# Moving four of the 24 down-projection weight-sum sets into the mixer heads and re-pacing the other twenty over the up-projection loop

A Trainium2 kernel in raw Bass, reviewed for correctness before it was run.

## The reference

~~~python
import jax, jax.numpy as jnp
from jax import lax
import numpy as np
D_MODEL = 2048
BATCH = 1
SEQ = 256
DEPTH = 1
CHUNK = 64
D_MIX = D_MODEL
D_MLSTM = D_MIX // 2
MLSTM_HEADS = 4
MLSTM_HEAD_DIM = D_MLSTM // MLSTM_HEADS
D_LRU = D_MIX - D_MLSTM
LRU_BLOCKS = 8
LRU_BLOCK_DIM = D_LRU // LRU_BLOCKS
LRU_CONV = 4
LRU_C = 8.0
D_FF = 5632
FFN_CONV = 3
EPS = 1e-6
PROJ_COLS = 4 * D_MLSTM + 2 * MLSTM_HEADS + 2 * D_LRU
kernel_name = "hymba_mlstm_rglru_convffn"
def rmsnorm(x, g):
    xf = x.astype(jnp.float32)
    r = xf * lax.rsqrt(jnp.mean(xf * xf, axis=-1, keepdims=True) + EPS)
    return (r * g.astype(jnp.float32)).astype(x.dtype)
def causal_dwconv(x, w, b):
    K = w.shape[0]
    S = x.shape[1]
    xp = jnp.pad(x, ((0, 0), (K - 1, 0), (0, 0)))
    out = b + xp[:, 0:S, :] * w[0]
    for j in range(1, K):
        out = out + xp[:, j:j + S, :] * w[j]
    return out
def mlstm_chunkwise(q, k, v, i_pre, f_pre, head_g):
    B, S, H, dh = q.shape
    NC, L = S // CHUNK, CHUNK
    f32 = jnp.float32
    def to_chunks(t):
        t = t.astype(f32).reshape((B, NC, L, H) + t.shape[3:])
        return jnp.moveaxis(t, 3, 1)
    q = to_chunks(q) * (MLSTM_HEAD_DIM ** -0.5)
    k, v = to_chunks(k), to_chunks(v)
    ig = to_chunks(i_pre)
    logf = jax.nn.log_sigmoid(to_chunks(f_pre))
    b = jnp.cumsum(logf, axis=-1)
    b_tot = b[..., -1]
    w_end = b_tot[..., None] - b + ig
    m_loc = jnp.max(w_end, axis=-1)
    e_end = jnp.exp(w_end - m_loc[..., None])
    C_loc = jnp.einsum('bhcl,bhclk,bhclv->bhckv', e_end, k, v)
    n_loc = jnp.einsum('bhcl,bhclk->bhck', e_end, k)
    def step(carry, inp):
        C, n, m = carry
        bt, ml, Cl, nl = inp
        m_new = jnp.maximum(bt + m, ml)
        a = jnp.exp(bt + m - m_new)
        c = jnp.exp(ml - m_new)
        C_new = a[..., None, None] * C + c[..., None, None] * Cl
        n_new = a[..., None] * n + c[..., None] * nl
        return (C_new, n_new, m_new), (C, n, m)
    init = (jnp.zeros((B, H, dh, dh), f32), jnp.zeros((B, H, dh), f32), jnp.zeros((B, H), f32))
    xs = (jnp.moveaxis(b_tot, 2, 0), jnp.moveaxis(m_loc, 2, 0),
          jnp.moveaxis(C_loc, 2, 0), jnp.moveaxis(n_loc, 2, 0))
    _, (C_prev, n_prev, m_prev) = lax.scan(step, init, xs)
    C_prev = jnp.moveaxis(C_prev, 0, 2)
    n_prev = jnp.moveaxis(n_prev, 0, 2)
    m_prev = jnp.moveaxis(m_prev, 0, 2)
    causal = jnp.tril(jnp.ones((L, L), dtype=bool))
    D = b[..., :, None] - b[..., None, :] + ig[..., None, :]
    D = jnp.where(causal, D, -jnp.inf)
    m_inter = b + m_prev[..., None]
    m_t = jnp.maximum(m_inter, jnp.max(D, axis=-1))
    Wqk = jnp.einsum('bhctk,bhcsk->bhcts', q, k) * jnp.exp(D - m_t[..., None])
    e_inter = jnp.exp(m_inter - m_t)
    num = (jnp.einsum('bhcts,bhcsv->bhctv', Wqk, v)
           + e_inter[..., None] * jnp.einsum('bhctk,bhckv->bhctv', q, C_prev))
    den = jnp.sum(Wqk, axis=-1) + e_inter * jnp.einsum('bhctk,bhck->bhct', q, n_prev)
    h = num / jnp.maximum(jnp.abs(den), jnp.exp(-m_t))[..., None]
    h = h * lax.rsqrt(jnp.mean(h * h, axis=-1, keepdims=True) + EPS)
    h = h * head_g.astype(f32)[None, :, None, None, :]
    return jnp.moveaxis(h, 1, 3).reshape(B, S, H * dh)
def rglru(x_r, conv_w, conv_b, wa, ba, wx, bx, lam):
    B, S, _ = x_r.shape
    f32 = jnp.float32
    xc = causal_dwconv(x_r.astype(f32), conv_w.astype(f32), conv_b.astype(f32))
    xb = xc.reshape(B, S, LRU_BLOCKS, LRU_BLOCK_DIM)
    r = jax.nn.sigmoid(jnp.einsum('bsni,nij->bsnj', xb, wa.astype(f32)).reshape(B, S, D_LRU) + ba)
    i = jax.nn.sigmoid(jnp.einsum('bsni,nij->bsnj', xb, wx.astype(f32)).reshape(B, S, D_LRU) + bx)
    log_a = -LRU_C * r * jax.nn.softplus(-lam.astype(f32))
    a = jnp.exp(log_a)
    u = jnp.sqrt(-jnp.expm1(2.0 * log_a)) * (i * xc)
    def combine(e1, e2):
        a1, b1 = e1
        a2, b2 = e2
        return a1 * a2, a2 * b1 + b2
    _, h = lax.associative_scan(combine, (a, u), axis=1)
    return h
def setup_inputs(seed: int = 0) -> dict:
    key = jax.random.key(seed)
    ks = jax.random.split(key, 24)
    f32 = jnp.float32
    def nrm(k, shape, scale):
        return jax.random.normal(k, shape, f32) * scale
    x = jax.random.normal(ks[0], (BATCH, SEQ, D_MODEL), f32)
    norm_mix_g = 1.0 + nrm(ks[1], (DEPTH, D_MODEL), 0.02)
    w_in = nrm(ks[2], (DEPTH, D_MODEL, PROJ_COLS), D_MODEL ** -0.5)
    i_bias = nrm(ks[3], (DEPTH, MLSTM_HEADS), 0.1)
    f_bias = jnp.linspace(3.0, 6.0, MLSTM_HEADS, dtype=f32)[None, :] + nrm(ks[4], (DEPTH, MLSTM_HEADS), 0.1)
    b_gate_m = jnp.concatenate([i_bias, f_bias], axis=-1)
    mlstm_norm_g = 1.0 + nrm(ks[5], (DEPTH, MLSTM_HEADS, MLSTM_HEAD_DIM), 0.02)
    lru_conv_w = nrm(ks[6], (DEPTH, LRU_CONV, D_LRU), LRU_CONV ** -0.5)
    lru_conv_b = nrm(ks[7], (DEPTH, D_LRU), 0.01)
    lru_wa = nrm(ks[8], (DEPTH, LRU_BLOCKS, LRU_BLOCK_DIM, LRU_BLOCK_DIM), LRU_BLOCK_DIM ** -0.5)
    lru_ba = nrm(ks[9], (DEPTH, D_LRU), 0.01)
    lru_wx = nrm(ks[10], (DEPTH, LRU_BLOCKS, LRU_BLOCK_DIM, LRU_BLOCK_DIM), LRU_BLOCK_DIM ** -0.5)
    lru_bx = nrm(ks[11], (DEPTH, D_LRU), 0.01)
    u = jax.random.uniform(ks[12], (DEPTH, D_LRU), f32, 0.9, 0.999)
    a_base = u ** (1.0 / LRU_C)
    lru_lambda = jnp.log(a_base) - jnp.log1p(-a_base)
    w_out = nrm(ks[13], (DEPTH, D_MIX, D_MODEL), D_MIX ** -0.5)
    norm_ffn_g = 1.0 + nrm(ks[14], (DEPTH, D_MODEL), 0.02)
    w_up = nrm(ks[15], (DEPTH, D_MODEL, 2 * D_FF), D_MODEL ** -0.5)
    ffn_conv_w = nrm(ks[16], (DEPTH, FFN_CONV, D_FF), FFN_CONV ** -0.5)
    ffn_conv_b = nrm(ks[17], (DEPTH, D_FF), 0.01)
    w_down = nrm(ks[18], (DEPTH, D_FF, D_MODEL), D_FF ** -0.5)
    norm_final_g = 1.0 + nrm(ks[19], (D_MODEL,), 0.02)
    return {"x": x, "norm_mix_g": norm_mix_g, "w_in": w_in, "b_gate_m": b_gate_m,
            "mlstm_norm_g": mlstm_norm_g, "lru_conv_w": lru_conv_w, "lru_conv_b": lru_conv_b,
            "lru_wa": lru_wa, "lru_ba": lru_ba, "lru_wx": lru_wx, "lru_bx": lru_bx,
            "lru_lambda": lru_lambda, "w_out": w_out, "norm_ffn_g": norm_ffn_g, "w_up": w_up,
            "ffn_conv_w": ffn_conv_w, "ffn_conv_b": ffn_conv_b, "w_down": w_down,
            "norm_final_g": norm_final_g}
def reference(x, norm_mix_g, w_in, b_gate_m, mlstm_norm_g, lru_conv_w, lru_conv_b,
              lru_wa, lru_ba, lru_wx, lru_bx, lru_lambda, w_out, norm_ffn_g, w_up,
              ffn_conv_w, ffn_conv_b, w_down, norm_final_g):
    B, S, _ = x.shape
    H, dh = MLSTM_HEADS, MLSTM_HEAD_DIM
    split_at = [D_MLSTM, 2 * D_MLSTM, 3 * D_MLSTM, 4 * D_MLSTM,
                4 * D_MLSTM + 2 * H, 4 * D_MLSTM + 2 * H + D_LRU]
    for l in range(DEPTH):
        n1 = rmsnorm(x, norm_mix_g[l])
        proj = n1 @ w_in[l]
        q, k, v, o_pre, if_pre, x_r, g_r = jnp.split(proj, split_at, axis=-1)
        if_pre = if_pre.astype(jnp.float32) + b_gate_m[l].astype(jnp.float32)
        i_pre, f_pre = if_pre[..., :H], if_pre[..., H:]
        h_m = mlstm_chunkwise(q.reshape(B, S, H, dh), k.reshape(B, S, H, dh),
                              v.reshape(B, S, H, dh), i_pre, f_pre, mlstm_norm_g[l])
        h_m = jax.nn.sigmoid(o_pre.astype(jnp.float32)) * h_m
        h_r = rglru(x_r, lru_conv_w[l], lru_conv_b[l], lru_wa[l], lru_ba[l],
                    lru_wx[l], lru_bx[l], lru_lambda[l])
        h_r = h_r * jax.nn.gelu(g_r.astype(jnp.float32))
        mix = jnp.concatenate([h_m, h_r], axis=-1).astype(x.dtype)
        x = x + mix @ w_out[l]
        n2 = rmsnorm(x, norm_ffn_g[l])
        gate, up = jnp.split(n2 @ w_up[l], 2, axis=-1)
        gate = causal_dwconv(gate, ffn_conv_w[l], ffn_conv_b[l])
        x = x + (jax.nn.silu(gate) * up) @ w_down[l]
    return rmsnorm(x, norm_final_g)
_drawn_inputs = setup_inputs
def setup_inputs(seed=0):
    import zlib
    import numpy as np
    out = dict(_drawn_inputs(seed))
    spreads = {}
    factors = {'norm_mix_g': 3.001,
     'mlstm_norm_g': 18.877,
     'lru_conv_b': 3.18,
     'lru_ba': 39.115,
     'lru_bx': 29.799,
     'norm_ffn_g': 3.978,
     'ffn_conv_b': 24.074,
     'norm_final_g': 8.469}
    for name, (base, spread) in spreads.items():
        noise = np.random.default_rng([zlib.crc32(name.encode()), seed]).standard_normal(out[name].shape)
        drawn = base * np.exp(spread * noise) if base else spread * noise
        out[name] = __import__('jax').numpy.asarray(drawn.astype(out[name].dtype))
    for name, factor in factors.items():
        out[name] = (out[name] * factor).astype(out[name].dtype)
    return out
~~~

## The kernel before

This version passed the check below.

Parts that the change does not touch are left out, as marked.

~~~python
from contextlib import ExitStack
import concourse.bass as bass
from concourse import mybir
F32 = mybir.dt.float32
F32R = mybir.dt.float32r
ALU = mybir.AluOpType
ACT = mybir.ActivationFunctionType
P = 128
D = 2048
S = 256
KT = D // P
ROWS = S // P
H = 4
DH = 256
D_M = H * DH
D_L = D - D_M
LBLK = D_L // P
TAPS = 4
D_FF = 5632
FT = D_FF // P
FTAPS = 3
EPS = 1e-6
LRU_C = 8.0
RING = 4
CH = 4
COLS = 256
WROW = COLS + 4 * 4
HALF = CH * COLS
BANK = 512
MIX_GROUPS = 6
OUT_BODIES = KT // RING
UP_ITERS = D_FF // COLS
RUNS, RUN_PAIRS = 4, 3
PAIRS = RUNS * RUN_PAIRS
RUN_TILES = RING + 2 * RUN_PAIRS
RUN_ITERS = RUN_TILES // 2
PAIR_SLOTS = 4
RUN_SLOTS = RING + PAIR_SLOTS * RUN_PAIRS
ACT_SLOTS = FT + 2 * PAIRS
DOWN_BODIES = (FT - 2 * PAIRS) // RING
UP_UNITS = 2 * RING * (UP_ITERS - 1)
SUMS_AT = [1 + (UP_UNITS - 9) * t // (2 * PAIRS - 1) for t in range(2 * PAIRS)]
SUMS_STORE = 6
G_MIX = 0
G_OUT = G_MIX + H * MIX_GROUPS
G_UP = G_OUT + 2 * OUT_BODIES
G_DOWN = G_UP + 2 * UP_ITERS
G_END = G_DOWN + 2 * DOWN_BODIES
NOT_BANKED = 2 * OUT_BODIES
FREE_AT_START = 2
B11, B22, B21, T1, T3, T2, T4 = 0, 1, 2, 4, 5, 6, 7
PLAIN, SUMS = 3, 4
S_WEIGHTS = 8
A21, A11, A22, A12, S1, S3, S2, S4 = range(8)
A_COLS = 7 * P
S_PARTS, T_SUMS, S_STEPS, S_LOADS = 4, 3, 2, 32
S_BANKS = 4
BANK_A, BANK_C, BANK_D, BANK_E = range(S_BANKS)
PAR_GMIX = 0
PAR_GFFN = PAR_GMIX + KT
PAR_HEAD = PAR_GFFN + KT
PAR_LRU = PAR_HEAD + 2 * H
LRU_PAR = 8
PAR_FFN = PAR_LRU + LBLK * LRU_PAR
FFN_PAR = 4
PAR_GATE = PAR_FFN + FT * FFN_PAR
NPAR = PAR_GATE + 1
F_ROW = 32
C_ID, C_TRI = 0, P
NCONST = 2 * P
SSQ, BASE, STD, C_EPS, RSTD, WARM, C_TINY, SSQ_LAST = 0, 4, 6, 8, 10, 12, 13, 14
PIECES = [[(0, HALF), (HALF, D)], [(0, HALF), (HALF, HALF + BANK), (HALF + BANK, D)]]
Y_PIECES = [(0, COLS), (COLS, HALF), (HALF, HALF + COLS), (HALF + COLS, D)]
X_PIECES = [[(0, BANK), (BANK, D)], [(0, BANK), (BANK, BANK + 768), (BANK + 768, D)]]
WARM_UP, KEEP_WARM = 6, 2
TINY = 1e-34
FLOOR_LN = 47.0
# ... lines 78 to 85 left out
def hybrid_block(nc, x, w_in, w_out, w_up, w_down, wa, wx, gate_w, par_in, const_in, gfin_in, out):
    with ExitStack() as ctx:
        def sem(name):
            return ctx.enter_context(nc.semaphore(name))
        def sb(name, shape, dt=F32, where=ctx):
            return where.enter_context(nc.sbuf_tensor(name, shape, dt))
# ... lines 92 to 165 left out
        sums_dram = nc.dram_tensor("sums", [RUNS * 2 * RUN_PAIRS, P, SUMS * BANK], F32, kind="Internal").ap()
        rows_dram = nc.dram_tensor("rows", [H, S], F32, kind="Internal").ap()
        ps = ctx.enter_context(nc.psum_tensor("ps", [P, 8, BANK], F32))
        B_SC, B_R, B_PV, B_DEN = 4, 5, 6, 7
        H_DEN, H_EPS, H_SSQ, H_STD, H_RSTD = range(5)
        B_I = B_SC
# ... lines 172 to 214 left out
        E2 = Steps(pe_step, E1.end(H), "row0_0 " + early + "row0_1 row1_1 " + late + "rB")
        A2 = Steps(act_step, A1.end(H), "warm sq0_0 sq1_0 " + early + "sq0_1 sq1_1 sq1_2 " + late + "std0 std1")
        V2 = Steps(dve_step, V1.end(H), "out0_0 out1_0 " + early + "base out0_1 out1_1 out1_2 base1 fpad " + late + rows)
        A3 = Steps(act_step, A2.end(), "silu")
        V3 = Steps(dve_step, V2.end(), "fr c0_0 c1_0 c0_1 c1_1 c0_2 c1_2 act")
        L3 = Steps(pool_step, L1.end(H), "fs_r")
        ED = Steps(pe_step, E2.end(), "row0_0 row0_1 row1_1")
        A4 = Steps(act_step, A3.end(UP_ITERS), "copy0 warm sq0_0 sq1_0 copy1 sq0_1 std0 y0_0 y0_1 sq1_1 sq1_2 std1 y1_0 y1_1")
        of_pairs = " ".join(f"{name}{{0}}" for name in ("xa", "u", "xu", "z", "xz", "xd")) + " "
        V4 = Steps(dve_step, V3.end(UP_ITERS), of_pairs.format(0) + "out0_0 out1_0 " + of_pairs.format(1) + "base out0_1 rstd0 y0_2 y0_3 out1_1 out1_2 base1 rstd1 y1_2 y1_3")
        L4 = Steps(pool_step, L3.end(UP_ITERS), "xg0 xg1")
        def at_start(run):
            return isinstance(run, int) and run == 0
        def place_of(i):
            return i % 2
        def nth_there(half, run, i):
            return (run + half * RUNS) * ((RUN_PAIRS + 1 - place_of(i)) // 2) + i // 2
        def nth_pair(half, run, i):
            return run * RUN_PAIRS + (half * PAIRS + i)
        raw_flat = raw[:].rearrange("p s n -> p (s n)")
        pair_raw = s_raw[:], raw_flat
        pair_w = s_w[:], w[:].rearrange("p s c a n -> p (s c a n)").rearrange("p (m a n) -> p m a n", m=S_WEIGHTS, a=2)
        pair_act = s_act[:], aT[:].rearrange("p s a n -> p (s a n)").rearrange("p (a n) -> p a n", a=2)
        def pair_source(run, i):
            first = run * RUN_SLOTS + (RING + PAIR_SLOTS * i)
            return act[:, bass.ds(first, PAIR_SLOTS), :].rearrange("p k n -> p (k n)")[:, P:P + A_COLS]
        def first_place(k):
            bank = (4, 5, 6, 2)[k] if k < CH else (7, 3, 4, 5, 6, 7)[k // 2 - 2]
            return ps[:, bank, 0:S] if k < CH else ps[:, bank, k % 2 * S:(k % 2 + 1) * S]
        def last_in_bank(k):
            return k if k < CH else k | 1
        def freed(n):
            return n + (1 + FREE_AT_START)
        def after(eng, steps, name, i=0):
            eng.wait_ge(steps.sem, steps.after(name, i))
# ... lines 250 to 259 left out
        def _(sp):
            x_rows = x.rearrange("a (r p) d -> p (a r) d", p=P)
            def load_x(first, last, landed):
                sp.dma_start(xres[:, :, first:last], x_rows[:, :, first:last]).then_inc(landed, 16)
            def load_first(s, c, landed):
                sp.dma_start(raw[:, s, c * COLS:c * COLS + BANK].rearrange("p (c n) -> p c n", c=CH // 2),
                             in_v[s, :, c:c + CH // 2, COL_V:COL_V + COLS]).then_inc(landed, 16)
            def load(group, s, src, dst):
                sp.wait_ge(lo_ready, group * RING + s + 1)
                sp.dma_start(dst, src).then_inc(raw_landed[s], 16)
            in_v = w_in.rearrange("(s c p) n -> s p c n", c=CH, p=P)
            up_v = w_up.rearrange("(s c p) n -> s p c n", c=CH, p=P)
            def load_group(group, view, col, behind=None):
                for s in range(RING):
                    load(group, s, view[s, :, :, bass.ds(col, COLS)],
                         raw[:, s, :].rearrange("p (c n) -> p c n", c=CH))
                    if behind:
                        behind(s)
            def load_body(group, weights, first, half, pair_before=None):
                rows = weights.rearrange("(k p) n -> p k n", p=P)
                for s in range(RING):
                    src, dst = rows[:, bass.ds(first + s, 1), half * HALF:(half + 1) * HALF], raw[:, s, :].rearrange("p (b n) -> p b n", b=1)
                    if pair_before is None:
                        load(group, s, src, dst)
                    else:
                        sp.wait_ge(s_lo_ready, pair_before * S_PARTS + (1 if s < 2 else S_PARTS))
                        sp.dma_start(dst, src).then_inc(raw_landed[s], 16)
            down_rows = w_down.rearrange("(k p) n -> k p n", p=P)
            def load_for_sums(t, row):
                run, q = divmod(t, 2 * RUN_PAIRS)
                half, i = divmod(q, RUN_PAIRS)
                k = run * RUN_TILES + (RING + 2 * i) + row
                if t:
                    sp.wait_ge(t_summed, T_SUMS * (t - 1) + (T_SUMS if row else 1))
                sp.dma_start(s_raw[:, row * HALF:(row + 1) * HALF], down_rows[k, :, half * HALF:(half + 1) * HALF]).then_inc(t_raw_landed, 16)
            def store_sums(t, part):
                sp.wait_ge(t_summed, T_SUMS * t + (T_SUMS if part else 1))
                sp.dma_start(sums_dram[t, :, part * HALF:(part + 1) * HALF], s_raw[:, (2 + part) * HALF:(3 + part) * HALF]).then_inc(t_stored, 16)
            def load_pair(half, run, i):
                place, p = place_of(i), nth_pair(half, run, i)
                cols = half * HALF
                k = run * RUN_TILES + (RING + 2 * i)
                dst = pair_raw[place]
                upper = down_rows[bass.ds(k, 1), :, cols + BANK:cols + HALF].rearrange("k p n -> p (k n)")
                lower = down_rows[bass.ds(k + 1, 1), :, cols:cols + HALF].rearrange("k p n -> p (k n)")
                sums = sums_dram[bass.ds(run * (2 * RUN_PAIRS) + (half * RUN_PAIRS + i), 1)].rearrange("t p n -> p (t n)")
                if i == 1:
                    g = run + (G_DOWN + half * DOWN_BODIES)
                    sp.wait_ge(lo_ready, g * RING + (RING + 2))
                elif i:
                    sp.wait_ge(s_lo_ready, p * S_PARTS + (1 - 2 * S_PARTS))
                elif half or not at_start(run):
                    sp.wait_ge(s_lo_ready, p * S_PARTS + (1 - S_PARTS))
                sp.dma_start(dst[:, 0:BANK], upper).then_inc(plain_landed[place], 16)
                sp.dma_start(dst[:, BANK:BANK + HALF], lower).then_inc(plain_landed[place], 16)
                if i == 1:
                    sp.wait_ge(lo_ready, g * RING + 2 * RING)
                elif i:
                    sp.wait_ge(s_lo_ready, p * S_PARTS - S_PARTS)
                elif half or not at_start(run):
                    sp.wait_ge(s_lo_ready, p * S_PARTS)
                sp.dma_start(dst[:, 2 * HALF:4 * HALF], sums).then_inc(sums_landed[place], 16)
            COL_Q, COL_K, COL_V, COL_O, COL_XR, COL_GR = 0, D_M, 2 * D_M, 3 * D_M, 4 * D_M + 2 * H, 4 * D_M + 2 * H + D_L
            wa_v = wa.rearrange("(i b) k j -> i k b j", b=2)
            wx_v = wx.rearrange("(i b) k j -> i k b j", b=2)
            def load_head(i, last):
                g0 = i * MIX_GROUPS + 3
                for g, col in enumerate((COL_O, COL_XR, COL_GR)):
                    load_group(g0 + g, in_v, i * COLS + col)
                    if g == 0:
                        sp.wait_ge(pe_step, E1.after("lru", i - 1))
                        for n, view in enumerate((wa_v, wx_v)):
                            sp.dma_start(lru_w[:, :, n, :], view[bass.ds(i, 1)].rearrange("i k b j -> k (i b) j")).then_inc(lru_w_landed, 16)
                if not last:
                    for g, col in enumerate((COL_V, COL_Q, COL_K)):
                        load_group(g0 + 3 + g, in_v, i * COLS + (col + COLS))
            load_x(0, COLS, x_first_landed)
            sp.wait_ge(lo_ready, RING)
            load_first(0, 0, w_first_landed[0])
            load_x(COLS, BANK, x_landed[0])
            load_first(0, CH // 2, raw_landed[0])
            for s in range(1, RING):
                load_x(s * BANK, (s + 1) * BANK, x_landed[s])
                load_first(s, 0, w_first_landed[s])
                load_first(s, CH // 2, raw_landed[s])
            load_group(1, in_v, COL_Q)
            load_group(2, in_v, COL_K)
            with sp.Fori(0, H - 1) as i:
                load_head(i, False)
            load_head(H - 1, True)
            for half in range(2):
                with sp.Fori(0, OUT_BODIES) as b:
                    load_body(b + (G_OUT + half * OUT_BODIES), w_out, b * RING, half)
            def load_up(j, g, behind=None):
                load_group(j * 2 + (G_UP + g), up_v, j * COLS + g * D_FF, behind)
            for g in range(2):
                load_up(0, g)
            after(sp, A2, "std1")
            for j in range(1, UP_ITERS):
                for g in range(2):
                    def sums_of(s, unit=(2 * (j - 1) + g) * RING):
                        here = unit + s
                        for part in range(2):
                            if here + 1 - part in SUMS_AT:
                                load_for_sums(SUMS_AT.index(here + 1 - part), part)
                            if here - SUMS_STORE - part in SUMS_AT:
                                store_sums(SUMS_AT.index(here - SUMS_STORE - part), part)
                    load_up(j, g, sums_of)
            load_body(G_DOWN, w_down, 0, 0)
            sp.wait_ge(t_stored, 32 * 2 * PAIRS)
            def load_pairs(half, run):
                for i in range(RUN_PAIRS):
                    load_pair(half, run, i)
            for half in range(2):
                g0 = G_DOWN + half * DOWN_BODIES
                load_pairs(half, 0)
                with sp.Fori(1, RUNS) as run:
                    load_body(run + g0, w_down, run * RUN_TILES, half, nth_pair(half, run, -2))
                    load_pairs(half, run)
                load_body(g0 + RUNS, w_down, RUNS * RUN_TILES, half, nth_pair(half, RUNS, -2))
                for b in range(RUNS + 1, DOWN_BODIES):
                    load_body(g0 + b, w_down, FT + (b - DOWN_BODIES) * RING, half)
                if half == 0:
                    load_body(g0 + DOWN_BODIES, w_down, 0, 1)
            for r in range(ROWS):
                for steps, c in ((V4, 2), (A4, 0), (V4, 3), (A4, 1)):
                    if (r, c) != (1, 1):
                        after(sp, steps, f"y{r}_{c}")
                        store(sp, r, c)
            sp.wait_ge(stored, 16 * ROWS * len(Y_PIECES))
        @block.scalar
        def _(act_e):
# ... lines 392 to 394 left out
            def round_units(group, slots=range(RING), empty=False):
                for s in slots:
# ... lines 397 to 399 left out
                    act_fn(w[:, s, :, 0, :], raw[:, s, :].rearrange("p (c n) -> p c n", c=CH)).then_inc(hi_ready, 1)
            def round_tiles(src, first, slots=range(RING)):
                for s in slots:
                    act_fn(aT[:, s, 0, :], src[:, bass.ds(first + s, 1), :].rearrange("p a n -> p (a n)")).then_inc(a_hi_ready, 1)
            def copy_half(group, pair, dst):
                act_e.wait_ge(unit_used, group * RING + 2 * RING)
                act_fn(dst, ps[:, 2 * pair:2 * pair + 2, 0:COLS]).then_inc(half_copied, 1)
            def squares(A, r, n, V=None):
                if V:
# ... lines 409 to 566 left out
            head(H - 1, True)
            def prepare_body(src, group, first, pair_before=None):
                for s in range(RING):
                    if pair_before is not None:
                        act_e.wait_ge(s_used, pair_before * S_STEPS + (1 if s < 2 else S_STEPS))
                    round_units(group, [s])
                    if pair_before is not None:
                        act_e.wait_ge(s_used, pair_before * S_STEPS + S_STEPS)
                    round_tiles(src, first, [s])
            def pair_hi(half, run, i):
# ... lines 577 to 586 left out
                else:
                    act_e.wait_ge(unit_used, G_DOWN * RING + RING)
                act_fn(dst[:, 0:PLAIN, 0, :], src[:, 0:PLAIN * BANK].rearrange("p (m n) -> p m n", m=PLAIN)).then_inc(s_hi_ready, 1)
                if i == 1:
                    act_e.wait_ge(unit_used, g * RING + 2 * RING)
# ... lines 592 to 597 left out
                for m in (T1, T2):
                    act_fn(dst[:, m:m + 2, 0, :], src[:, m * BANK:(m + 2) * BANK].rearrange("p (m n) -> p m n", m=2)).then_inc(s_hi_ready, 1)
            def pairs_copy(half):
                act_e.wait_ge(s_used, S_STEPS * PAIRS * (half + 1))
                did(act_fn(s_out[:], ps[:, S_BANKS * half + BANK_A, :]), A4, f"copy{half}")
            def down():
                for half in range(2):
                    g0 = G_DOWN + half * DOWN_BODIES
                    def run_of_pairs(run):
                        for i in range(RUN_PAIRS):
                            pair_hi(half, run, i)
                        if half == 1 and at_start(run):
                            warm_sqrt(A4)
                            for r in range(ROWS):
                                squares(A4, r, 0, V4)
                        prepare_body(act, run + (g0 + 1), run * RUN_SLOTS + RUN_SLOTS, nth_pair(half, run, RUN_PAIRS - 2))
                    run_of_pairs(0)
                    with act_e.Fori(1, RUNS) as run:
                        run_of_pairs(run)
                    pairs_copy(half)
                    for b in range(RUNS + 1, DOWN_BODIES):
                        prepare_body(act, g0 + b, ACT_SLOTS + (b - DOWN_BODIES) * RING)
                    if half == 0:
                        prepare_body(act, g0 + DOWN_BODIES, 0)
            after(act_e, V1, "mixl", H - 1)
            for b in range(2, OUT_BODIES):
                prepare_body(mixT, G_OUT + b, b * RING)
            for b in range(OUT_BODIES):
                prepare_body(mixT, G_OUT + OUT_BODIES + b, b * RING)
                if b == 1:
                    warm_sqrt(A2)
                    for r in range(ROWS):
                        squares(A2, r, 0, V2)
                if b == 2:
                    for bank in range(4):
                        transposed_hi(A2, E2, PAR_GFFN, bank)
            round_units(G_UP, [0])
            squares(A2, 0, 1, V2)
            round_units(G_UP, [1, 2])
            squares(A2, 1, 1, V2)
            round_units(G_UP, [3])
# ... lines 639 to 648 left out
            gate_post(G_UP, 0)
            with act_e.Fori(0, UP_ITERS - 1) as j:
                round_units(j * 2 + (G_UP + 2))
                act_e.wait_ge(dve_step, V3.after("act", j - 1))
# ... lines 653 to 671 left out
        def _(dve):
            v = nc.vector
            def split_units(group, slots=range(RING)):
                for s in slots:
                    dve.wait_ge(hi_ready, group * RING + s + 1)
                    v.tensor_tensor(w[:, s, :, 1, :], raw[:, s, :].rearrange("p (c n) -> p c n", c=CH),
                                    w[:, s, :, 0, :], ALU.subtract).then_inc(lo_ready, 1)
            def split_tiles(src, first, count, slots=range(RING)):
                for s in slots:
                    dve.wait_ge(a_hi_ready, count + s + 1)
                    v.tensor_tensor(aT[:, s, 1, :], src[:, bass.ds(first + s, 1), :].rearrange("p a n -> p (a n)"),
                                    aT[:, s, 0, :], ALU.subtract).then_inc(a_lo_ready, 1)
            def add_half(n, pair, dst):
                dve.wait_ge(half_copied, n + 1)
                v.tensor_tensor(dst, ps[:, 2 * pair:2 * pair + 2, COLS:2 * COLS], dst, ALU.add).then_inc(group_free, 1)
            def norm_base(A, V):
                after(dve, A, "sq1_0")
# ... lines 689 to 731 left out
            def first_lo(s, c, n, ready):
                tiles = slice(s * CH + c, s * CH + c + n)
                v.tensor_tensor(w0[:, tiles, 1, 0:COLS], raw[:, s, c * COLS:(c + n) * COLS].rearrange("p (c n) -> p c n", c=n),
                                w0[:, tiles, 0, 0:COLS], ALU.subtract).then_inc(ready, 1)
            dve.wait_ge(gain_landed, 16)
            for c in range(CH // 2):
# ... lines 738 to 809 left out
            did(v.tensor_scalar(neg[:, 1, :], neg[:, 1, :], FLOOR_LN, None, ALU.min), V0, "neg_clip")
            split_units(2, range(2, RING))
            add_half(1, 1, qT[:])
            after(dve, A0, "lam_ln")
            after(dve, V0, "lam_relu")
            did(v.tensor_tensor(lp[:, 3, :], lp[:, 3, :], lp[:, 2, :], ALU.add), V0, "softplus")
# ... lines 816 to 819 left out
                after(dve, E0, f"gcol{r}")
                did(v.tensor_copy(gcol[:, r, :], ps[:, 5 + r, 0:H]), V0, f"gcol{r}")
            after(dve, E0, "fcol")
            did(v.tensor_copy(fcol[:].rearrange("p r h -> p (r h)"), ps[:, B_DEN, 0:ROWS * H]), V0, "fcol")
            v.memset(vN[:, :, DH:DH + 1], 1.0)
            did(v.memset(xr[:, :, 0:TAPS - 1], 0.0), V0, "pads")
            split_units(3)
            add_half(2, 0, kT[:])
            after(dve, V0, "pads")
            def head(i, last):
                g0 = i * MIX_GROUPS + 3
                def lpar(n, k):
                    return par[:, bass.ds(i * (2 * LRU_PAR) + (PAR_LRU + n * LRU_PAR + k), 1)]
                def chain(name):
                    after(dve, V1, name, i)
                dve.wait_ge(bc_landed, 16 * H)
                did(v.tensor_scalar(decay[:, 0:S], bc[:, bass.ds(i, 1), :].rearrange("p a t -> p (a t)"), gcol[:, 0, bass.ds(i, 1)], 0.0, ALU.add, ALU.min), V1, "arg0")
                did(v.tensor_scalar(decay[:, S:S + P], bc[:, bass.ds(i, 1), P:S].rearrange("p a t -> p (a t)"),
                                    gcol[:, 1, bass.ds(i, 1)], 0.0, ALU.add, ALU.min), V1, "arg1")
                split_units(g0 + 1, [0])
                after(dve, L1, "mask", i)
                after(dve, E1, "scores", i)
                did(v.scalar_tensor_tensor(out=pT[:], in0=ps[:, B_SC, 0:3 * P], scalar=DH ** -0.5, in1=decay[:],
                                           op0=ALU.mult, op1=ALU.mult), V1, "pT")
                split_units(g0 + 1, range(1, RING))
                add_half(g0, 1, oT[:])
                after(dve, E1, "pv", i)
                total = ps[:, B_PV:B_PV + ROWS, DH:DH + 1]
                did(v.scalar_tensor_tensor(out=hcol[:, H_DEN], in0=total, scalar=-1.0, in1=fcol[:, :, bass.ds(i, 1)],
                                           op0=ALU.mult, op1=ALU.max), V1, "dneg")
                chain("dneg")
                did(v.tensor_tensor(hcol[:, H_DEN], total, hcol[:, H_DEN], ALU.max), V1, "den")
                chain("den")
                did(v.scalar_tensor_tensor(out=hcol[:, H_EPS], in0=hcol[:, H_DEN], scalar=EPS, in1=hcol[:, H_DEN],
                                           op0=ALU.mult, op1=ALU.mult), V1, "dsq")
                split_units(g0 + 2)
                add_half(g0 + 1, 0, xr[:, :, TAPS - 1:])
                after(dve, A1, "hsq", i)
                chain("dsq")
                did(v.scalar_tensor_tensor(out=hcol[:, H_STD], in0=hcol[:, H_SSQ], scalar=1.0 / DH, in1=hcol[:, H_EPS],
                                           op0=ALU.mult, op1=ALU.add), V1, "hvar")
                dve.wait_ge(group_free, freed(g0 + 1))
                did(v.tensor_tensor(xr[:, :, TAPS - 1:], xr[:, :, TAPS - 1:], rB[:].to_broadcast([P, 2, S]), ALU.mult), V1, "xr_r")
                chain("xr_r")
                for k in range(TAPS):
# ... lines 865 to 867 left out
                    for n in range(2):
                        tap = xr[:, n, k:k + S]
                        if k == 0:
                            did(v.tensor_scalar(xc[:, n, :], tap, lpar(n, k), lpar(n, TAPS), ALU.mult, ALU.add),
                                V1, f"conv{n}_{k}")
                        else:
                            chain(f"conv{n}_{k - 1}")
                            did(v.scalar_tensor_tensor(out=xc[:, n, :], in0=tap, scalar=lpar(n, k), in1=xc[:, n, :],
# ... lines 876 to 925 left out
                if last:
                    second_body(2)
                    second_body(3)
                else:
                    split_units(g0 + 4)
                after(dve, A1, "g_tanh", i)
                did(v.scalar_tensor_tensor(out=gr2[:], in0=gr2[:], scalar=1.0, in1=gr[:], op0=ALU.add, op1=ALU.mult), V1, "gh")
                chain("gh")
                did(v.scalar_tensor_tensor(out=mixT[:, bass.ds(i * 2 + 2 * H, 2), :], in0=gr2[:], scalar=0.5, in1=lruH[:],
                                           op0=ALU.mult, op1=ALU.mult), V1, "mixl")
                if not last:
                    dve.wait_ge(half_copied, g0 + (3 + 1))
                    for r in range(ROWS):
                        ins = v.scalar_tensor_tensor(out=vN[:, r, 0:DH], in0=ps[:, r, COLS:2 * COLS], scalar=small[:, RSTD + r:RSTD + r + 1],
                                                     in1=vN[:, r, 0:DH], op0=ALU.mult, op1=ALU.add)
                    ins.then_inc(group_free, 1)
                    split_units(g0 + 5)
                    add_half(g0 + 4, 1, qT[:])
                    split_units(g0 + 6)
                    add_half(g0 + 5, 0, kT[:])
            with dve.Fori(0, H - 1) as i:
                head(i, False)
            head(H - 1, True)
            def add_residual(V, E, first_group, bodies, r, n):
                half = min(n, 1)
                if r == 0 or n == 1:
                    after(dve, E, f"row{r}_{half}")
                else:
                    dve.wait_ge(unit_used, (first_group + (half + 1) * bodies) * RING + RING)
                lo, hi = PIECES[r][n]
                bank = 4 * (1 - half) + 2 * r + (n == 2)
                if V is V4:
                    after(dve, V, f"xd{half}")
                did(v.tensor_tensor(xres[:, r, lo:hi], ps[:, bank:bank + (hi - lo) // BANK, :].rearrange("p a n -> p (a n)"),
                                    xres[:, r, lo:hi], ALU.add), V, f"out{r}_{n}")
            def split_body(src, group, first, count):
                for s in range(RING):
                    split_units(group, [s])
                    split_tiles(src, first, count, [s])
            def pair_lo(half, run, i):
                place, p = place_of(i), nth_pair(half, run, i)
                src, dst = pair_raw[place], pair_w[place]
                def low(n, out_, in_, hi):
                    dve.wait_ge(s_hi_ready, p * S_PARTS + (n + 1))
                    v.tensor_tensor(out_, in_, hi, ALU.subtract).then_inc(s_lo_ready, 1)
                low(0, dst[:, 0:PLAIN, 1, :], src[:, 0:PLAIN * BANK].rearrange("p (m n) -> p m n", m=PLAIN), dst[:, 0:PLAIN, 0, :])
                low(1, pair_act[place][:, 1, 0:A_COLS], pair_source(run, i), pair_act[place][:, 0, 0:A_COLS])
# ... lines 973 to 1048 left out
            def up_post(n, j, slot):
                add_half(n, 1, fu[:])
                dve.wait_ge(group_free, freed(n))
                after(dve, L3, "fs_r", j)
                did(v.tensor_tensor(act[:, bass.ds(slot, 2), :], fu[:], fs[:], ALU.mult), V3, "act")
            def row_sums(j, run, i):
                slots = act[:, bass.ds(run * RUN_SLOTS + (RING + PAIR_SLOTS * i), PAIR_SLOTS), :].rearrange("p k n -> p (k n)")
                p = run * RUN_PAIRS + i
                def block(n):
                    return slots[:, n * P:(n + 1) * P]
                after(dve, V3, "act", j)
                v.tensor_tensor(block(S1), block(A21), block(A22), ALU.add).then_inc(s_summed, 1)
                v.tensor_tensor(block(S3), block(A21), block(A11), ALU.subtract).then_inc(s_summed, 1)
                dve.wait_ge(s_summed, p * 4 + 1)
                v.tensor_tensor(block(S2), block(S1), block(A11), ALU.subtract).then_inc(s_summed, 1)
                dve.wait_ge(s_summed, p * 4 + 3)
                v.tensor_tensor(block(S4), block(A12), block(S2), ALU.subtract).then_inc(s_summed, 1)
            t_raw, t_out = (s_raw[:, n * 2 * HALF:(n + 1) * 2 * HALF].rearrange("p (m n) -> p m n", m=SUMS) for n in range(2))
            def weight_sums(t, first):
                if first:
                    dve.wait_ge(t_raw_landed, 32 * t + 32)
                    if t:
                        dve.wait_ge(t_stored, 32 * t)
                    v.tensor_tensor(t_out[:, 0:2, :], t_raw[:, 0:1, :].to_broadcast([P, 2, BANK]), t_raw[:, 1:3, :], ALU.subtract).then_inc(t_summed, 1)
                else:
                    dve.wait_ge(t_summed, t * T_SUMS + 1)
                    v.tensor_tensor(t_out[:, 2, :], t_raw[:, 2, :], t_out[:, 0, :], ALU.subtract).then_inc(t_summed, 1)
                    dve.wait_ge(t_summed, t * T_SUMS + 2)
                    v.tensor_tensor(t_out[:, 3, :], t_raw[:, 3, :], t_out[:, 2, :], ALU.subtract).then_inc(t_summed, 1)
            n_up = G_UP - NOT_BANKED
            split_units(G_UP + 1)
            row_scales(V2, E2)
            gate_post(n_up, 0)
            def up(j, slot, split):
                split(0, j * 2 + (G_UP + 2))
                up_post(j * 2 + (n_up + 1), j, slot)
                split(1, j * 2 + (G_UP + 3))
                gate_post(j * 2 + (n_up + 2), j + 1)
            for j in range(UP_ITERS - 1):
                def split_and_sum(n, group, unit=2 * j * RING):
                    for s in range(RING):
                        split_units(group, [s])
                        here = unit + n * RING + s
                        for part in range(2):
                            if here - 1 - part in SUMS_AT:
                                weight_sums(SUMS_AT.index(here - 1 - part), part == 0)
                run, it = divmod(j, RUN_ITERS)
                pair_n = it - RING // 2
                if run == RUNS:
                    up(j, ACT_SLOTS + 2 * (j - UP_ITERS), split_and_sum)
                else:
                    up(j, run * RUN_SLOTS + (2 * it if pair_n < 0 else RING + PAIR_SLOTS * pair_n), split_and_sum)
                    if pair_n >= 0:
                        row_sums(j, run, pair_n)
            for s in range(RING):
                split_units(G_DOWN, [s])
                split_tiles(act, 0, 2 * KT, [s])
            up_post(n_up + 2 * UP_ITERS - 1, UP_ITERS - 1, ACT_SLOTS - 2)
            down()
            dve.wait_ge(gfin_landed, 16)
            for r in range(ROWS):
                for n in range(1, len(PIECES[r])):
                    add_residual(V4, ED, G_DOWN, DOWN_BODIES, r, n)
                if r == 1:
# ... lines 1113 to 1119 left out
        def _(pool):
# ... lines 1121 to 1126 left out
            for h in range(H):
                pool.dma_start(bc[:, h], rows_dram[h:h + 1].to_broadcast([P, S])).then_inc(bc_landed, 16)
            with pool.Fori(0, H) as i:
                after(pool, V0, "tri1")
# ... lines 1131 to 1135 left out
            with pool.Fori(0, UP_ITERS) as j:
                after(pool, A3, "silu", j)
                did(nc.gpsimd.tensor_tensor(fs[:], fs[:], rB[:].to_broadcast([P, 2, S]), ALU.mult), L3, "fs_r")
            pool.wait_ge(s_used, S_STEPS * (PAIRS + RUN_PAIRS))
            pool.dma_start(gfin, gfin_in.to_broadcast([P, D])).then_inc(gfin_landed, 16)
            pool.wait_ge(gfin_landed, 16)
            pool.wait_ge(s_used, S_STEPS * 2 * PAIRS)
            for r in range(ROWS):
                after(pool, A4, f"sq{r}_0")
                did(nc.gpsimd.tensor_tensor(xn[:, r, 0:HALF], xres[:, r, 0:HALF], gfin[:, 0:HALF], ALU.mult), L4, f"xg{r}")
        @block.tensor
        def _(pe):
# ... lines 1148 to 1172 left out
            def part_of_unit(s, pair, tiles_of_k, rows_out=False, tiles=None):
# ... lines 1174 to 1187 left out
                return ins
            def unit(g, s, pair, rows_out=False, tiles=None):
                pe.wait_ge(lo_ready, g * RING + (s + 1 + RING))
                part_of_unit(s, pair, range(CH), rows_out, tiles).then_inc(unit_used, 1)
# ... lines 1192 to 1201 left out
            def transpose_x(b):
                pe.wait_ge(x_landed[b // 2] if b else x_first_landed, 16)
                if b >= 4:
                    after(pe, V0, f"k{(0, 1, 2, 5)[b - 4]}")
# ... lines 1206 to 1291 left out
            head(H - 1, True)
            def half_unit(first, bodies, count, half, E, b, s, r, opens=False, closes=False):
                bank0 = 4 * (1 - half)
                cut = slice(r * P, (r + 1) * P)
                if r == 0:
                    n_unit = b * RING + s
                    pe.wait_ge(lo_ready, n_unit + ((first + half * bodies) * RING + 1 + RING))
                    pe.wait_ge(a_lo_ready, n_unit + (count + half * bodies * RING + 1))
                last = closes and s == RING - 1
# ... lines 1301 to 1403 left out
_WEIGHTS = ["w_in", "w_out", "w_up", "w_down"]
def kernel(**inputs):
# ... lines 1406 to 1428 left out
    for name, array in arrays.items():
        in_map[f"{name}_dram"] = np.ascontiguousarray(array)
        args.append(nc.dram_tensor(f"{name}_dram", array.shape, F32, kind="ExternalInput").ap())
    y = nc.dram_tensor("y_dram", (1, S, D), F32, kind="ExternalOutput").ap()
# ... lines 1433 to 1436 left out
~~~

## The change

The down projection needs sums of weight blocks for 24 tile pairs. They are computed ahead of time from w_down and parked in the DRAM tensor `sums_dram`. The change does one set in each of the four mixer heads, using `s_raw` while it is otherwise idle, and leaves twenty sets for the up projection at one per iteration. Each set becomes one load, three vector operations and one store, addressed by `mixer_pair` and `up_pairs` instead of the old `SUMS_AT` schedule. New waits on `t_stored`, and a wait on `std1`, keep the sums clear of the other users of `s_raw`.

~~~diff
--- before.py
+++ after.py
@@ -37,11 +37,10 @@
 PAIR_SLOTS = 4
 RUN_SLOTS = RING + PAIR_SLOTS * RUN_PAIRS
 ACT_SLOTS = FT + 2 * PAIRS
 DOWN_BODIES = (FT - 2 * PAIRS) // RING
-UP_UNITS = 2 * RING * (UP_ITERS - 1)
-SUMS_AT = [1 + (UP_UNITS - 9) * t // (2 * PAIRS - 1) for t in range(2 * PAIRS)]
-SUMS_STORE = 6
+MIX_SUMS = 1
+MIX_SETS = MIX_SUMS * (H - 1) + 1
 G_MIX = 0
 G_OUT = G_MIX + H * MIX_GROUPS
 G_UP = G_OUT + 2 * OUT_BODIES
 G_DOWN = G_UP + 2 * UP_ITERS
@@ -230,8 +229,14 @@
         def nth_there(half, run, i):
             return (run + half * RUNS) * ((RUN_PAIRS + 1 - place_of(i)) // 2) + i // 2
         def nth_pair(half, run, i):
             return run * RUN_PAIRS + (half * PAIRS + i)
+        def mixer_pair(i, m):
+            return 1, i, RUN_PAIRS - 1
+        up_pairs = [(half, run, i) for half in range(2) for run in range(RUNS) for i in range(RUN_PAIRS)]
+        for i in range(H):
+            for m in range(MIX_SUMS if i < H - 1 else 1):
+                up_pairs.remove(mixer_pair(i, m))
         raw_flat = raw[:].rearrange("p s n -> p (s n)")
         pair_raw = s_raw[:], raw_flat
         pair_w = s_w[:], w[:].rearrange("p s c a n -> p (s c a n)").rearrange("p (m a n) -> p m a n", m=S_WEIGHTS, a=2)
         pair_act = s_act[:], aT[:].rearrange("p s a n -> p (s a n)").rearrange("p (a n) -> p a n", a=2)
@@ -284,26 +289,28 @@
                     else:
                         sp.wait_ge(s_lo_ready, pair_before * S_PARTS + (1 if s < 2 else S_PARTS))
                         sp.dma_start(dst, src).then_inc(raw_landed[s], 16)
             down_rows = w_down.rearrange("(k p) n -> k p n", p=P)
-            def load_for_sums(t, row):
-                run, q = divmod(t, 2 * RUN_PAIRS)
-                half, i = divmod(q, RUN_PAIRS)
-                k = run * RUN_TILES + (RING + 2 * i) + row
-                if t:
-                    sp.wait_ge(t_summed, T_SUMS * (t - 1) + (T_SUMS if row else 1))
-                sp.dma_start(s_raw[:, row * HALF:(row + 1) * HALF], down_rows[k, :, half * HALF:(half + 1) * HALF]).then_inc(t_raw_landed, 16)
-            def store_sums(t, part):
-                sp.wait_ge(t_summed, T_SUMS * t + (T_SUMS if part else 1))
-                sp.dma_start(sums_dram[t, :, part * HALF:(part + 1) * HALF], s_raw[:, (2 + part) * HALF:(3 + part) * HALF]).then_inc(t_stored, 16)
+            def sums_place(half, run, i):
+                return run * (2 * RUN_PAIRS) + (half * RUN_PAIRS + i)
+            def load_for_sums(half, run, i):
+                k = run * RUN_TILES + (RING + 2 * i)
+                for row in range(2):
+                    src = down_rows[bass.ds(k + row, 1), :, half * HALF:(half + 1) * HALF].rearrange("k p n -> p (k n)")
+                    sp.dma_start(s_raw[:, row * HALF:(row + 1) * HALF], src).then_inc(t_raw_landed, 16)
+            def store_sums(t, half, run, i):
+                dst = [sums_dram[bass.ds(sums_place(half, run, i), 1), :, part * HALF:(part + 1) * HALF].rearrange("t p n -> p (t n)") for part in range(2)]
+                sp.wait_ge(t_summed, t * T_SUMS + T_SUMS)
+                for part in range(2):
+                    sp.dma_start(dst[part], s_raw[:, (2 + part) * HALF:(3 + part) * HALF]).then_inc(t_stored, 16)
             def load_pair(half, run, i):
                 place, p = place_of(i), nth_pair(half, run, i)
                 cols = half * HALF
                 k = run * RUN_TILES + (RING + 2 * i)
                 dst = pair_raw[place]
                 upper = down_rows[bass.ds(k, 1), :, cols + BANK:cols + HALF].rearrange("k p n -> p (k n)")
                 lower = down_rows[bass.ds(k + 1, 1), :, cols:cols + HALF].rearrange("k p n -> p (k n)")
-                sums = sums_dram[bass.ds(run * (2 * RUN_PAIRS) + (half * RUN_PAIRS + i), 1)].rearrange("t p n -> p (t n)")
+                sums = sums_dram[bass.ds(sums_place(half, run, i), 1)].rearrange("t p n -> p (t n)")
                 if i == 1:
                     g = run + (G_DOWN + half * DOWN_BODIES)
                     sp.wait_ge(lo_ready, g * RING + (RING + 2))
                 elif i:
@@ -325,15 +332,19 @@
             def load_head(i, last):
                 g0 = i * MIX_GROUPS + 3
                 for g, col in enumerate((COL_O, COL_XR, COL_GR)):
                     load_group(g0 + g, in_v, i * COLS + col)
+                    if g == 1:
+                        load_for_sums(*mixer_pair(i, 0))
                     if g == 0:
                         sp.wait_ge(pe_step, E1.after("lru", i - 1))
                         for n, view in enumerate((wa_v, wx_v)):
                             sp.dma_start(lru_w[:, :, n, :], view[bass.ds(i, 1)].rearrange("i k b j -> k (i b) j")).then_inc(lru_w_landed, 16)
                 if not last:
                     for g, col in enumerate((COL_V, COL_Q, COL_K)):
                         load_group(g0 + 3 + g, in_v, i * COLS + (col + COLS))
+                        if g == 0:
+                            store_sums(i * MIX_SUMS, *mixer_pair(i, 0))
             load_x(0, COLS, x_first_landed)
             sp.wait_ge(lo_ready, RING)
             load_first(0, 0, w_first_landed[0])
             load_x(COLS, BANK, x_landed[0])
@@ -343,29 +354,33 @@
                 load_first(s, 0, w_first_landed[s])
                 load_first(s, CH // 2, raw_landed[s])
             load_group(1, in_v, COL_Q)
             load_group(2, in_v, COL_K)
+            after(sp, A0, "std1")
             with sp.Fori(0, H - 1) as i:
                 load_head(i, False)
             load_head(H - 1, True)
             for half in range(2):
                 with sp.Fori(0, OUT_BODIES) as b:
                     load_body(b + (G_OUT + half * OUT_BODIES), w_out, b * RING, half)
+                if half == 0:
+                    store_sums(MIX_SETS - 1, *mixer_pair(H - 1, 0))
             def load_up(j, g, behind=None):
                 load_group(j * 2 + (G_UP + g), up_v, j * COLS + g * D_FF, behind)
             for g in range(2):
                 load_up(0, g)
             after(sp, A2, "std1")
             for j in range(1, UP_ITERS):
                 for g in range(2):
-                    def sums_of(s, unit=(2 * (j - 1) + g) * RING):
-                        here = unit + s
-                        for part in range(2):
-                            if here + 1 - part in SUMS_AT:
-                                load_for_sums(SUMS_AT.index(here + 1 - part), part)
-                            if here - SUMS_STORE - part in SUMS_AT:
-                                store_sums(SUMS_AT.index(here - SUMS_STORE - part), part)
+                    def sums_of(s, n=j - 1, first=g == 0):
+                        if first and s == RING - 1:
+                            if 0 < n <= len(up_pairs):
+                                store_sums(MIX_SETS + n - 1, *up_pairs[n - 1])
+                            if n < len(up_pairs):
+                                load_for_sums(*up_pairs[n])
                     load_up(j, g, sums_of)
+            if len(up_pairs) == UP_ITERS - 1:
+                store_sums(2 * PAIRS - 1, *up_pairs[-1])
             load_body(G_DOWN, w_down, 0, 0)
             sp.wait_ge(t_stored, 32 * 2 * PAIRS)
             def load_pairs(half, run):
                 for i in range(RUN_PAIRS):
@@ -625,8 +640,9 @@
             for b in range(OUT_BODIES):
                 prepare_body(mixT, G_OUT + OUT_BODIES + b, b * RING)
                 if b == 1:
                     warm_sqrt(A2)
+                    act_e.wait_ge(t_stored, 32 * MIX_SETS)
                     for r in range(ROWS):
                         squares(A2, r, 0, V2)
                 if b == 2:
                     for bank in range(4):
@@ -825,8 +841,16 @@
             did(v.memset(xr[:, :, 0:TAPS - 1], 0.0), V0, "pads")
             split_units(3)
             add_half(2, 0, kT[:])
             after(dve, V0, "pads")
+            t_raw, t_out = (s_raw[:, n * 2 * HALF:(n + 1) * 2 * HALF].rearrange("p (m n) -> p m n", m=SUMS) for n in range(2))
+            def weight_sum(t, n):
+                if n == 0:
+                    dve.wait_ge(t_raw_landed, t * 32 + 32)
+                    v.tensor_tensor(t_out[:, 0:2, :], t_raw[:, 0:1, :].to_broadcast([P, 2, BANK]), t_raw[:, 1:3, :], ALU.subtract).then_inc(t_summed, 1)
+                else:
+                    dve.wait_ge(t_summed, t * T_SUMS + n)
+                    v.tensor_tensor(t_out[:, n + 1, :], t_raw[:, n + 1, :], t_out[:, 2 * n - 2, :], ALU.subtract).then_inc(t_summed, 1)
             def head(i, last):
                 g0 = i * MIX_GROUPS + 3
                 def lpar(n, k):
                     return par[:, bass.ds(i * (2 * LRU_PAR) + (PAR_LRU + n * LRU_PAR + k), 1)]
@@ -851,9 +875,12 @@
                 did(v.tensor_tensor(hcol[:, H_DEN], total, hcol[:, H_DEN], ALU.max), V1, "den")
                 chain("den")
                 did(v.scalar_tensor_tensor(out=hcol[:, H_EPS], in0=hcol[:, H_DEN], scalar=EPS, in1=hcol[:, H_DEN],
                                            op0=ALU.mult, op1=ALU.mult), V1, "dsq")
-                split_units(g0 + 2)
+                for s in range(RING):
+                    split_units(g0 + 2, [s])
+                    if s < T_SUMS:
+                        weight_sum(i * MIX_SUMS, s)
                 add_half(g0 + 1, 0, xr[:, :, TAPS - 1:])
                 after(dve, A1, "hsq", i)
                 chain("dsq")
                 did(v.scalar_tensor_tensor(out=hcol[:, H_STD], in0=hcol[:, H_SSQ], scalar=1.0 / DH, in1=hcol[:, H_EPS],
@@ -942,8 +969,9 @@
                     split_units(g0 + 5)
                     add_half(g0 + 4, 1, qT[:])
                     split_units(g0 + 6)
                     add_half(g0 + 5, 0, kT[:])
+                dve.wait_ge(t_stored, i * (32 * MIX_SUMS) + 32)
             with dve.Fori(0, H - 1) as i:
                 head(i, False)
             head(H - 1, True)
             def add_residual(V, E, first_group, bodies, r, n):
@@ -1062,20 +1090,8 @@
                 dve.wait_ge(s_summed, p * 4 + 1)
                 v.tensor_tensor(block(S2), block(S1), block(A11), ALU.subtract).then_inc(s_summed, 1)
                 dve.wait_ge(s_summed, p * 4 + 3)
                 v.tensor_tensor(block(S4), block(A12), block(S2), ALU.subtract).then_inc(s_summed, 1)
-            t_raw, t_out = (s_raw[:, n * 2 * HALF:(n + 1) * 2 * HALF].rearrange("p (m n) -> p m n", m=SUMS) for n in range(2))
-            def weight_sums(t, first):
-                if first:
-                    dve.wait_ge(t_raw_landed, 32 * t + 32)
-                    if t:
-                        dve.wait_ge(t_stored, 32 * t)
-                    v.tensor_tensor(t_out[:, 0:2, :], t_raw[:, 0:1, :].to_broadcast([P, 2, BANK]), t_raw[:, 1:3, :], ALU.subtract).then_inc(t_summed, 1)
-                else:
-                    dve.wait_ge(t_summed, t * T_SUMS + 1)
-                    v.tensor_tensor(t_out[:, 2, :], t_raw[:, 2, :], t_out[:, 0, :], ALU.subtract).then_inc(t_summed, 1)
-                    dve.wait_ge(t_summed, t * T_SUMS + 2)
-                    v.tensor_tensor(t_out[:, 3, :], t_raw[:, 3, :], t_out[:, 2, :], ALU.subtract).then_inc(t_summed, 1)
             n_up = G_UP - NOT_BANKED
             split_units(G_UP + 1)
             row_scales(V2, E2)
             gate_post(n_up, 0)
@@ -1084,15 +1100,16 @@
                 up_post(j * 2 + (n_up + 1), j, slot)
                 split(1, j * 2 + (G_UP + 3))
                 gate_post(j * 2 + (n_up + 2), j + 1)
             for j in range(UP_ITERS - 1):
-                def split_and_sum(n, group, unit=2 * j * RING):
+                def split_and_sum(n, group):
                     for s in range(RING):
                         split_units(group, [s])
-                        here = unit + n * RING + s
-                        for part in range(2):
-                            if here - 1 - part in SUMS_AT:
-                                weight_sums(SUMS_AT.index(here - 1 - part), part == 0)
+                        if n == 1 and s < 2 and j < len(up_pairs):
+                            for m in range(1) if s == 0 else range(1, T_SUMS):
+                                if s == 0:
+                                    dve.wait_ge(t_stored, 32 * (MIX_SETS + j))
+                                weight_sum(MIX_SETS + j, m)
                 run, it = divmod(j, RUN_ITERS)
                 pair_n = it - RING // 2
                 if run == RUNS:
                     up(j, ACT_SLOTS + 2 * (j - UP_ITERS), split_and_sum)
~~~

## The check

The check is the build for the chip, then a run in the instruction-level simulator with its race detector on. The run must end, and the outputs must be finite and agree with the reference within bounds. The ways it can end:

A. it passes
B. a data race: two accesses to the same memory (SBUF, PSUM or DRAM) that nothing orders, a PSUM bank conflict among them
C. a semaphore race: a wait that different increments can meet, or an increment or clear that is not ordered with a wait and can change what the wait sees
D. deadlock or hang: instructions wait on each other for ever, whether the build finds the cycle, the simulator stops, or the run times out
E. NaN or inf turns up in an output or on the way
F. wrong values: finite, but they differ from the reference by more than the check allows
G. a read of memory that was never written or still holds another tile's data, or an access out of bounds
H. the build refuses the kernel: no space, an operand or instruction that the hardware rules do not allow, or a check of the builder such as low-precision accumulation
I. the chip stops the program with an error

## The review, before the run

**Set accounting.** `MIX_SETS = 1*3+1 = 4`, and `up_pairs` holds 24-4 = 20 entries. `UP_ITERS-1` is 21, so n runs 0..20. The store of the last set falls at n = 20 inside the loop, and the trailing `if len(up_pairs) == UP_ITERS - 1` is rightly skipped. The total is 24 stores of 32, which matches `sp.wait_ge(t_stored, 32 * 2 * PAIRS)`.

**Arithmetic and addresses.** `weight_sum` with n = 1 and 2 reads `t_out` blocks 0 and 2, as before. `sums_place` is used on both the store and the load side. The `bass.ds(...)` slices have the same form as those already in `load_pair`. Safe.

**`s_raw` input half.** Loads of set t+1 follow `store_sums(t)` in SP order, and that store waits `t_summed >= 3t+3`. The vector engine has therefore finished reading. `t_raw_landed` never has two sets in flight. Safe.

**`s_raw` output half.** In heads 0 to 2, DVE ends with `dve.wait_ge(t_stored, i * (32 * MIX_SUMS) + 32)` before the next head writes `t_out`. In the up loop it waits `32 * (MIX_SETS + j)`, and SP has issued exactly that many stores by then. Safe.

**Other users of `s_raw`.** `after(sp, A0, "std1")` and `act_e.wait_ge(t_stored, 32 * MIX_SETS)` imply that the squares scratch shares this memory. The allocation is not shown, so some doubt remains there.

**Progress in heads 0 to 2.** SP issues the store after loading group g0+3, which needs only the split of g0+2. DVE does that split around `weight_sum`, long before its end-of-head wait. No cycle.

**Progress in the last head: least trust.** The new DVE wait is indented at the level of `head`, not under `if not last`. It therefore also runs in `head(H - 1, True)` with i = 3, asking for `t_stored >= 128`. Only three sets (96) have been stored by then.

The fourth store is `store_sums(MIX_SETS - 1, ...)`. SP reaches it only after the whole `with sp.Fori(0, OUT_BODIES) as b` of half 0, which is four bodies.

Each `load` into `raw[:, s]` waits `lo_ready >= group*RING + s + 1`. PE's wait for unit (g, s), `g * RING + (s + 1 + RING)`, shows that splitting (g, s) brings the count to 4g+s+5. `G_OUT` is 24. Body 3 is group 27, and its slot 0 waits for 109, which is the split of group 26 (body 2), slot 0. The one-group-back dependency is also forced by the reuse of the four `raw` slots.

DVE cannot have split body 2 by then. ACT rounds it in `for b in range(2, OUT_BODIES): prepare_body(mixT, G_OUT + b, ...)`, after `after(act_e, V1, "mixl", H - 1)`. `split_units` needs that `hi_ready`. On DVE, `mixl` of the last head is followed only by the skipped `if not last` block and then the new wait. The last head's own splits stop at `second_body(3)`, which takes the place of group g0+4 = 25 (body 1).

The cycle is therefore:
- SP, at body 3, waits for DVE to split body 2.
- DVE, at the end of the last head, waits for `t_stored` 128.
- `t_stored` 128 needs the store that SP issues after body 3.

ACT can round body 2, but then stops because body 3 never lands. PE lacks body 2's low parts. No other engine increments `t_stored`. The Trainium skill's page on debugging hangs lists an unsatisfiable set of semaphore waits as a cause of kernel hangs, and this is one.

ACT's own wait for 128 already orders the squares, so the last-head DVE wait appears unnecessary. Putting it under `if not last`, or issuing the fourth store before body 3's loads, would break the cycle.

**Could something fail earlier?** The sums in heads 0 to 2 are fully ordered. Only a hidden overlap of `s_raw` with mixer buffers could trip the detector first.

Chances: A 3%, B 4%, C 1%, D 89%, E 0.5%, F 1%, G 0.5%, H 1%, I 0%.

Forecast: D

## The result

The version deadlocked.

~~~text
DeadlockException: Deadlock detected!
simulate(): machine quiescent with 5 timeline(s) still parked — deadlock:
  core 0 I-1881: parked on SemWait { wait: SyncWait { sync_type: semaphore, id: 120, ant_name: Some("raw_landed0"), wait_mode: sem_ge_imm, wait_value: Some(448), wait_reg: None }, receive_overhead_ns: 4 }
  core 0 I-3349: parked on SemWait { wait: SyncWait { sync_type: semaphore, id: 132, ant_name: Some("t_stored"), wait_mode: sem_ge_imm, wait_value: Some(128), wait_reg: None }, receive_overhead_ns: 11 }
  core 0 I-5050: parked on SemWait { wait: SyncWait { sync_type: semaphore, id: 144, ant_name: Some("dve_step"), wait_mode: sem_ge_imm, wait_value: Some(201), wait_reg: None }, receive_overhead_ns: 8 }
  core 0 I-6243: parked on SemWait { wait: SyncWait { sync_type: semaphore, id: 125, ant_name: Some("lo_ready"), wait_mode: sem_ge_reg, wait_value: None, wait_reg: Some("PE_tmp_6239") }, receive_overhead_ns: 12 }
  core 0 I-8085: parked on SemWait { wait: SyncWait { sync_type: semaphore, id: 125, ant_name: Some("lo_ready"), wait_mode: sem_ge_reg, wait_value: None, wait_reg: Some("SP_tmp_396") }, receive_overhead_ns: 0 }
  Core 0: DVE waits for SP, SP waits for DVE.
  The program has branches, so an instruction said to be still to come may never run.
  Core 0: DVE is stuck at I-3349 (EventSemaphore, just before kernel.py:693): t_stored (Sem132) is 96 and must be >= 128. SP I-439 (DMACopy, kernel.py:304) would add 16, but comes 13 instructions after I-8085, where SP is stuck; 41 more instructions would add to it.
  Core 0: SP is stuck at I-8085 (FusedRegOps, just before kernel.py:274): lo_ready (Sem125) is 108 and must be >= 109. DVE I-3350 (TensorTensor, kernel.py:693) would add 1, but comes 1 instruction after I-3349, where DVE is stuck; 223 more instructions would add to it.
  Core 0: PE is stuck at I-6243 (RegisterAlu, just before kernel.py:1322): lo_ready (Sem125) is 108 and must be >= 109. DVE I-3350 (TensorTensor, kernel.py:693) would add 1, but comes 1 instruction after I-3349, where DVE is stuck; 223 more instructions would add to it.
  Core 0: ACT is stuck at I-1881 (EventSemaphore, just before kernel.py:409): raw_landed0 (Sem120) is 432 and must be >= 448. SP I-405 (DMACopy, kernel.py:274) adds 16 on each pass of its loop, and SP is stuck in that loop at I-8085; 51 more instructions would add to it.
[cut]
~~~

## The repair

A later version passed the same check. Against the failing version:

~~~diff
--- before.py
+++ after.py
@@ -964,19 +964,19 @@
                     dve.wait_ge(half_copied, g0 + (3 + 1))
                     for r in range(ROWS):
                         ins = v.scalar_tensor_tensor(out=vN[:, r, 0:DH], in0=ps[:, r, COLS:2 * COLS], scalar=small[:, RSTD + r:RSTD + r + 1],
                                                      in1=vN[:, r, 0:DH], op0=ALU.mult, op1=ALU.add)
                     ins.then_inc(group_free, 1)
                     split_units(g0 + 5)
                     add_half(g0 + 4, 1, qT[:])
                     split_units(g0 + 6)
                     add_half(g0 + 5, 0, kT[:])
-                dve.wait_ge(t_stored, i * (32 * MIX_SUMS) + 32)
+                    dve.wait_ge(t_stored, i * (32 * MIX_SUMS) + 32)
             with dve.Fori(0, H - 1) as i:
                 head(i, False)
             head(H - 1, True)
             def add_residual(V, E, first_group, bodies, r, n):
                 half = min(n, 1)
                 if r == 0 or n == 1:
                     after(dve, E, f"row{r}_{half}")
                 else:
                     dve.wait_ge(unit_used, (first_group + (half + 1) * bodies) * RING + RING)
~~~

## Why

**The fault.** The line that causes it is the new last statement of the vector engine's `head`: `dve.wait_ge(t_stored, i * (32 * MIX_SUMS) + 32)`. It is indented one level too shallow, outside `if not last`. It therefore also runs in `head(H - 1, True)`, where i = 3 and the target is 3·32 + 32 = 128.

**Who can supply 128.** Each `store_sums` call issues two DMAs that add 16 each, so one set is worth 32. For i = 0 to 2 the store sits in `load_head` under `if not last`, and `t_stored` reaches 96. The fourth set is stored by `store_sums(MIX_SETS - 1, *mixer_pair(H - 1, 0))`. That line stands after the half-0 loop `with sp.Fori(0, OUT_BODIES) as b`.

**The two engines in code order.**
- SP: loads of output bodies 0 to 3, then the fourth store. Each load first waits `lo_ready >= group * RING + s + 1`. `G_OUT` is 24, so body 3 is group 27 and its slot 0 waits for 27·4 + 1 = 109.
- DVE: splits of the last head up to body 1 (group 25), then the wait for 128, then the split of body 2 (group 26). Splitting (g, s) brings `lo_ready` to 4g + s + 5. The last split before the wait gives 100 + 3 + 5 = 108, and the first one after it would give 104 + 5 = 109.

SP stands before the store and waits for the split that follows the DVE wait. DVE stands before that split and waits for the store. Each holds what the other needs.

**The message agrees number by number.** DVE is stuck with `t_stored` at 96, needing 128. SP is stuck with `lo_ready` at 108, needing 109. The missing increment is DVE I-3350, one instruction after the wait at I-3349. The missing store, SP I-439, comes 13 instructions after the place where SP is stuck. "41 more instructions would add to it" also fits: 21 sets remain, each with two DMAs, which is 42 in all.

PE is stuck on the same `lo_ready` 109. ACT is stuck on `raw_landed0` at 432, needing 448. Group g lands slot 0 at 16·(g + 1), so ACT has body 2 and waits for body 3, which SP has not loaded. Both are consequences of the cycle.

**The repair.** The only changed line moves the wait under `if not last`. Heads 0 to 2 keep it, before the next head's `weight_sum` overwrites `t_out`, which the previous store reads. In the last head it disappears. DVE goes on to split body 2, SP loads body 3 and issues the fourth store.

This is a cure and does not merely silence the check. The protection that the dropped wait would have given is already present in two other lines. The next `t_out` write on DVE waits `32 * (MIX_SETS + j)`, which is 128 at j = 0. ACT waits `32 * MIX_SETS` before the squares. SP issues the fourth store before it loads anything of half 1, so ACT's wait at b = 1 of the second half can be met. The repaired version passed with the race detector on.

The rest of the change (`mixer_pair`, `up_pairs`, `weight_sum`, the one-per-iteration schedule, the wait on `std1`) stayed as it was. Of it, the place of the fourth store is the other half of the cycle; the rest takes no part in the deadlock.

**Not settled.** The fifth parked timeline, waiting on `dve_step` 201, is Pool by elimination. The printed message breaks off before naming it, and the line it stands at is left out. Issuing the fourth store before body 3's loads instead was not run.

## On a chip

It would hang on a chip as well: the cycle follows from the program order of two engines and from semaphore targets, so no timing can break it. This rests on the code and on the Trainium skill's page "Debugging Trainium Hangs", which names unsatisfiable semaphore waits as a kernel-level cause of hangs; it was not run on a chip.

## The review in hindsight

The review was right, and it placed the cycle where the simulator found it. The deciding step was to notice the indentation, "The new DVE wait is indented at the level of `head`, not under `if not last`", and then to evaluate the wait at i = 3 instead of only for the loop trips: 128 needed, 96 stored.

It then looked for the fourth store in SP's order and found it behind body 3. From the visible formulas it computed that SP would wait for `lo_ready` 109, which only the split of body 2, slot 0, supplies. The tool reported exactly 109. It also predicted that ACT would round body 2 and stop for body 3, and that PE would lack body 2's low parts; both appear in the message.

Of the two remedies it offered, the first is the repair that passed. The second was not run. No real flaw shows in the argument.

## What to carry to other kernels

When a loop body is also called once more as a peeled last trip, evaluate every new wait at that last index, and find the exact instruction that supplies its final count. If that supplier sits elsewhere for the last trip, as the fourth store did here after a further loop of loads, write down both engines in code order and check that nothing before the supplier needs work placed after the wait. Before dropping, on the last trip, a wait that protects a buffer for the next one, check that some other wait stands before each later use of the buffer, on every engine that touches it.
